# A change to a kernel

A Trainium2 kernel in raw Bass. Each change is traced through the code before it is run; then its result is given, and at the end why.

## The inputs

From the reference program:

~~~python
D_MODEL = 1024
BATCH = 1
SEQ = 128
DEPTH = 2
DEC_BATCH = 1
DEC_SEQ = 128
PAST_LEN = 128
GRID_W = 64
GLA_HEADS = 4
GLA_DK = 64
GLA_DV = 128
GLA_KEY = GLA_HEADS * GLA_DK
GLA_VAL = GLA_HEADS * GLA_DV
GLA_GATE_RANK = 16
GLA_GATE_NORM = 16.0
GLA_CHUNK = 64
CONV_CH = 256
CONV_WIDTH = 31
NA_HEADS = 4
NA_HD = 64
NA_DIM = NA_HEADS * NA_HD
NA_WIN_ROWS = 8
NA_WIN_COLS = 16
NA_QBLOCK = 16
NA_KBLOCK = NA_QBLOCK + NA_WIN_COLS
MIX_WIDTH = GLA_VAL + CONV_CH + NA_DIM
IN_SPLITS = (GLA_KEY, GLA_KEY, GLA_VAL, GLA_VAL, 2 * GLA_GATE_RANK, 2 * CONV_CH, NA_DIM, NA_DIM, NA_DIM)
IN_WIDTH = 2 * GLA_KEY + 2 * GLA_VAL + 2 * GLA_GATE_RANK + 2 * CONV_CH + 3 * NA_DIM
N_EXPERTS = 64
TOP_K = 8
N_GROUPS = 8
TOPK_GROUPS = 4
EXPERT_DIM = 256
SHARED_DIM = 256
ROUTED_SCALE = 2.5
MOE_BLOCK = 128
EPS = 1e-6
kernel_name = 'hybrid_gla_conv_natten_moe_diffusion_step'
~~~

The reference program's inputs, by name, type and shape:

~~~text
x_prompt: float32 [1, 128, 1024]
x_sample: float32 [1, 128, 1024]
state_gla: float32 [1, 2, 2, 4, 64, 128]
cache_na_k: float32 [1, 2, 4, 128, 64]
cache_na_v: float32 [1, 2, 4, 128, 64]
c: float32 [1, 1024]
c_ctx: float32 [1024]
w_ada: float32 [2, 1024, 6144]
b_ada: float32 [2, 6144]
norm_mix: float32 [2, 1024]
norm_ffn: float32 [2, 1024]
w_in: float32 [2, 1024, 2848]
gla_w_gate: float32 [2, 2, 16, 256]
gla_b_gate: float32 [2, 2, 256]
gla_out_norm: float32 [2, 128]
conv_dw: float32 [2, 31, 256]
conv_dw_b: float32 [2, 256]
conv_ln_g: float32 [2, 256]
conv_ln_b: float32 [2, 256]
conv_pw: float32 [2, 256, 256]
na_q_norm: float32 [2, 64]
na_k_norm: float32 [2, 64]
na_rpb: float32 [2, 4, 15, 31]
w_out: float32 [2, 1024, 1024]
router_w: float32 [2, 1024, 64]
router_bias: float32 [2, 64]
exp_w_gate: float32 [2, 64, 1024, 256]
exp_w_up: float32 [2, 64, 1024, 256]
exp_w_down: float32 [2, 64, 256, 1024]
sh_w_gate: float32 [2, 1024, 256]
sh_w_up: float32 [2, 1024, 256]
sh_w_down: float32 [2, 256, 1024]
~~~

## The kernel

This version passes the check below. Parts that the changes do not touch are left out, as marked.

~~~python
import concourse.bass as bass
from concourse import mybir
F32 = mybir.dt.float32
BF16 = mybir.dt.bfloat16
I32 = mybir.dt.int32
U16 = mybir.dt.uint16
ALU = mybir.AluOpType
ACT = mybir.ActivationFunctionType
AX = mybir.AxisListType
P = 128
D = 1024
KT = D // P
DEPTH = 2
STREAMS = 2
# ... lines 15 to 22 left out
GRID_W = 64
WIN_ROWS = 8
WIN_COLS = 16
RPB_COLS = 2 * WIN_COLS - 1
RPB_HEAD = (2 * WIN_ROWS - 1) * RPB_COLS
# ... lines 28 to 33 left out
FF = 256
ROUTED_SCALE = 2.5
EPS = 1e-6
LEVELS = 7
NEVER = -1e30
RSQRT_SEED = float(0x5F3759DF)
# ... lines 40 to 43 left out
ADA_CHUNKS = 12
ADA_FIRST = 4
# ... lines 46 to 49 left out
ADA_LATER = ADA_CHUNKS - ADA_FIRST
ADA_MADE = [ADA_CHUNKS] * (DEPTH - 1) + [ADA_LATER]
def chunk_list(ada_chunks):
# ... lines 53 to 58 stand in the diff
ADA_GLA = 5
UNITS_IN = [(I_CONV, 0, 2 * RANK, True, None)] + [(I_CONV, 2 * RANK + P * j, P, True, None) for j in range(4)]
# ... lines 61 to 73 left out
TILE = 32
HALVES, UNEVEN, FOUR = (2, 2), (3, 1), (1, 1, 1, 1)
WIDTHS = [HALVES, FOUR, (4,), UNEVEN, (2, 1, 1), HALVES, FOUR, UNEVEN, HALVES, HALVES, UNEVEN, FOUR, HALVES, UNEVEN,
          HALVES, FOUR, HALVES, UNEVEN, HALVES, UNEVEN, FOUR, HALVES, HALVES, UNEVEN, HALVES, FOUR]
PASSES = len(WIDTHS)
WIDE = [sum(ws.count(w) for ws in WIDTHS) for w in range(5)]
def placed():
    at = {w: sum(WIDE[w + 1:]) for w in range(1, 5)}
    experts = []
    for ws in WIDTHS:
        first = 0
        experts.append([])
        for w in ws:
            experts[-1].append((at[w], first, w))
            at[w] += 1
            first += w
    return experts
PLACED = placed()
LOADED = [(p, r) for p, experts in enumerate(PLACED) for r, first, w in experts]
# ... lines 93 to 106 stand in the diff
    pT_shown=1, pT_ready=1, pv_shown=1, cat_na=1, decay_shown=8, E_ready=8, X_ready=8, pair_shown=16,
    masked=8, o_shown=8, go_ready=2, goT_shown=2, g1_shown=4, g1_kept=4, h_shown=2, h_copied=2,
    cat_gla=2, st_pre=1, st_exp=1, kd_ready=1, st_shown=1, st_kept=1, mix_shown=4, x_mid=4, logits_shown=2,
    scored=2, g2_shown=1, g2_kept=1, hs1=2, hs2=2, hs3=2, ordered=1, tables_shown=1, tables_kept=1,
# ... lines 111 to 117 stand in the diff
    flat = rpb.rearrange("l h r c -> l (h r c)")
    first = head * RPB_HEAD + (WIN_ROWS - 2 + half) * RPB_COLS + (WIN_COLS - 1) - (GRID_W - 1)
    row = flat[layer, first:first + 1]
# ... lines 121 to 124 left out
def build(nc, A):
    def sb(name, shape, dt=F32):
# ... lines 127 to 131 left out
    current = [0]
    def past(name):
        return PER_LAYER[name] * current[0]
# ... lines 135 to 138 left out
    ada = store[:, 0:1536].rearrange("p (c n) -> p c n", c=ADA_CHUNKS)
# ... lines 140 to 142 left out
    gains = store[0:2 * KT, 2816:2944]
    bias_rows = store[0:4 * ADA_FIRST, 2944:3072]
# ... lines 145 to 161 left out
    pick = sb("pick", [P, 4, STREAMS, P])
# ... lines 163 to 210 left out
    X = hT[:, :, :].rearrange("p k n -> p (k n)").rearrange("p (b l n) -> p b l n", b=2, n=P)
# ... lines 212 to 215 left out
    g2 = cat[:, :, :].rearrange("p k n -> p (k n)").rearrange("p (s n) -> p s n", s=2)
    silu = v[:, 1, :].rearrange("p (s n) -> p s n", s=STREAMS)
    acts = kT[:, :, :]
    turn = v[:, 0, :]
# ... lines 220 to 223 left out
    hTf = hT[:, :, :].rearrange("p k n -> p (k n)")
    Y = hTf[:, D:2 * D]
# ... lines 226 to 228 left out
    S = tmf[:, 384:640].rearrange("p (s n) -> p s n", s=STREAMS)
# ... lines 230 to 253 left out
    ps = nc.alloc_psum_tensor("ps", [P, 8, 512], F32)
    def bank(b, lo=0, hi=512):
        return ps[:, b, lo:hi]
# ... lines 257 to 260 left out
    def steps_done(eng):
        eng.wait_ge(s["const_step"], const_steps[0])
    def keep(view, cond, fill, base, pattern, mult):
        step(nc.gpsimd.affine_select(out=view, in_=view, compare_op=cond, fill=fill, base=base,
                                     pattern=pattern, channel_multiplier=mult))
# ... lines 266 to 287 left out
    CONSTANTS = ((cs, 0.0), (ident, 0.0), (flip, 0.0), (pick, 0.0), (mf, 1.0), (mb, 1.0), (suf, 1.0), (maskf, 1.0),
# ... lines 289 to 292 left out
    def dma_in(eng, out, in_, sem):
        eng.dma_start(out, in_).then_inc(sem, 16)
# ... lines 295 to 297 left out
        earlier = sum(pre_slot(m) == pre_slot(n) for m in range(n + 1))
# ... lines 299 to 327 left out
    with nc.Block() as block:
        @block.sync
# ... lines 330 to 359 stand in the diff
                    if kind == "ada":
                        dma_in(sp, ada_weights(pre_slot(n)), ada_columns(layer, ADA_FIRST + m) if m < ADA_LATER else
                               ada_columns(layer + 1, m - ADA_LATER), sem)
                    elif kind == "in":
                        c0, cw = IN_CHUNKS[m]
                        dma_in(sp, slot[:, 0:KT * cw].rearrange("p (k n) -> p k n", k=KT),
                               A["w_in"][layer, :, c0:c0 + cw].rearrange("(k p) n -> p k n", p=P), sem)
                    elif kind == "out":
                        c0 = 512 * m
                        dma_in(sp, slot[:, 0:KT * 512].rearrange("p (k n) -> p k n", k=KT),
                               A["w_out"][layer, :, c0:c0 + 512].rearrange("(k p) n -> p k n", p=P), sem)
# ... lines 371 to 374 left out
                    if n == 1:
                        sp.wait_ge(s["const_set"], len(CONSTANTS))
# ... lines 377 to 397 left out
                    if n == PRE_SLOTS:
                        if layer:
                            experts_done(3)
                        else:
                            sp.wait_ge(s["first_done"], ADA_FIRST)
                        for half in range(2):
                            for hh in range(HEADS):
                                sp.dma_start(
                                    biasr[64 * half:64 * (half + 1), hh, :].rearrange("p (r k) -> p r k", k=GRID_W),
                                    rpb_window(A["na_rpb"], layer, hh, half)).then_inc(s["attn_in"], 16)
# ... lines 408 to 423 left out
                def down_free(k):
                    slot = expert_slot(k)
                    if k >= SLOTS:
                        sp.wait_ge(s["Y_shown"], past("Y_shown") + 2 * EXPERT_PASS[k - SLOTS] + 2)
# ... lines 428 to 431 left out
                for p in range(PASSES):
                    wave = [k for k in range(EXPERTS) if EXPERT_PASS[k] == p]
                    e = {}
                    for k in wave:
# ... lines 436 to 438 left out
                        load_gate_up(sp, expert_slot(k),
                                     [A[w][layer, bass.ds(e[k], 1)][0] for w in ("exp_w_gate", "exp_w_up")],
                                     gate_in[expert_slot(k)])
                    for k in wave:
# ... lines 443 to 452 stand in the diff
            nc.vector.tensor_scalar(r0, v, -0.5, None, ALU.mult)
            for _ in range(3):
# ... lines 455 to 460 stand in the diff
        N_IN, N_QK, N_CONV, N_GLA, N_FFN = 0, 1, 2, 3, 5
# ... lines 462 to 465 left out
        half_ss = sm[:, 228:232]
# ... lines 467 to 469 left out
        def decayed(eng, tt, g):
# ... lines 471 to 475 left out
            for lv in range(LEVELS):
                w = P >> (lv + 1)
                for part, src in ((0, (k_, q_)[dr]), (1, (q_, k_)[dr])):
                    views = [t.rearrange("p (b a r) -> p b a r", a=2, r=w)[:, :, part, :]
                             for t in (X[:, dr, lv, :], E[:, dr, lv, :], src)]
                    last = tt(*views, ALU.mult)
            if st == 1:
# ... lines 483 to 488 stand in the diff
            pe.wait_ge(s["c_step"], 1)
            def first_product(n):
# ... lines 491 to 499 stand in the diff
                def show(n, st, b):
                    for c in range(4):
                        last = mm(bank(b, P * c, P * (c + 1)), pick[:, c, st, :], ada[:, n, :], start=True, stop=True)
                    return last
                def modulation(k, b):
                    if k == 0:
                        pe.wait_ge(s["norm_in"], past("norm_in") + 48)
# ... lines 507 to 513 left out
                    last.then_inc(s["mod_shown"], 1)
                def turn_x(k, st):
                    pe.wait_ge(s["diag_ready"], past("diag_ready") + STREAMS * k + st + 1)
                    for kt in range(KT):
                        last = mm(bank(4 * st + kt // 4, P * (kt % 4), P * (kt % 4 + 1)), x[:, st, P * kt:P * (kt + 1)],
                                  diag[:, st, :], start=True, stop=True)
                        if kt % 4 == 3:
# ... lines 521 to 539 stand in the diff
                pe.wait_ge(s["hT_ready"], past("hT_ready") + 2 * STREAMS)
                def project(c, units=None):
                    mine = [u for u, unit in enumerate(UNITS_IN) if unit[0] == c]
                    for u in mine if units is None else mine[units]:
                        if u == mine[0]:
                            pre_loaded(pe, AT[current[0]]["in", c])
# ... lines 546 to 551 left out
                        for kt in range(KT):
                            if by_channel:
                                last = mm(ps[0:w, b, 0:STREAMS * P], wt[:, kt, :], hT[:, kt, :],
                                          start=(kt == 0), stop=(kt == KT - 1))
                            else:
# ... lines 557 to 562 stand in the diff
                for c in range(2):
                    last = nc.tensor.transpose(bank(5, 64 * c, 64 * c + R_END), vec[:, P * c:P * (c + 1)],
                                               ident[0:R_END, 0:R_END])
                last.then_inc(s["vec_shown"], 1)
                project(I_CONV, slice(4, 5))
                pe.wait_ge(s["proj_kept"], past("proj_kept") + 1)
# ... lines 569 to 575 stand in the diff
                pe.wait_ge(s["conv_ready"], past("conv_ready") + 1)
                for st in range(STREAMS):
                    for c in range(2):
                        at = 256 * st + P * c
                        last = nc.tensor.transpose(bank(4, at, at + P), cacc[:, c, st, :], ident[:])
# ... lines 581 to 583 left out
                for b, c0 in ((2, 0), (3, 256)):
                    for a in range(PAIRS):
                        for st in range(STREAMS):
                            at = 256 * a + P * st
# ... lines 588 to 594 left out
                for c in range(2):
                    for st in range(STREAMS):
                        at = 256 * c + P * st
# ... lines 598 to 601 left out
                pe.wait_ge(s["ada_kept"], past("ada_kept") + ADA_IN)
# ... lines 603 to 759 left out
                pe.wait_ge(s["mod_ready"], past("mod_ready") + 2)
# ... lines 761 to 813 left out
                def tiles(p):
                    k0 = EXPERT_PASS.index(p)
                    return [(TILE * (first + i), expert_slot(k0 + c))
                            for c, (r, first, w) in enumerate(PLACED[p]) for i in range(w)]
# ... lines 818 to 823 left out
                def turn_weights():
                    for st in range(STREAMS):
                        nc.tensor.transpose(bank(5, FF + P * st, FF + P * (st + 1)),
                                            S[:, st], ident[:])
                def turn_acts():
                    a_in = acts[:, 0, :].rearrange("t (p j) -> t j p", j=2)
# ... lines 830 to 843 stand in the diff
                    return last
                pe.wait_ge(s["G_ready"], past("G_ready") + 1)
# ... lines 846 to 853 left out
                pe.wait_ge(s["X_kept"], past("X_kept") + 1)
# ... lines 855 to 862 left out
                for p in range(PASSES):
# ... lines 864 to 867 left out
                    pe.wait_ge(s["X_kept"], past("X_kept") + 2 * p + 2)
                    gate_up_pass(q, tiles(p)).then_inc(s["gu_done"], 1)
                    if p:
                        pe.wait_ge(s["Y_kept"], past("Y_kept") + 2 * p)
                        scatter().then_inc(s["scattered"], 1)
# ... lines 873 to 882 left out
                    down_pass(tiles(p), 0).then_inc(s["Y_shown"], 1)
# ... lines 884 to 899 stand in the diff
                        tokens = pe.value_load(left_i[0:1, bass.ds(k, 1)], min_val=0, max_val=STREAMS * P)
                        for r in range(LEFT_ROUNDS):
                            m = k * LEFT_ROUNDS + r + 1
                            with pe.If(tokens > P * r):
# ... lines 904 to 914 left out
                                down_pass(left_tiles, 0).then_inc(s["left_Ys"], 1)
                                pe.wait_ge(s["left_Yk"], m * 2 - 1)
                                down_pass(left_tiles, 1).then_inc(s["left_Ys"], 1)
                                pe.wait_ge(s["left_Yk"], m * 2)
                                scatter().then_inc(s["left_done"], 1)
                                pe.wait_ge(s["left_done"], m + 1)
                                pe.sem_inc(s["left_over"], 1)
                            with pe.Else():
                                for name, n in (("left_Xs", 2), ("left_gu", 1), ("left_turned", 1), ("left_Ys", 2),
                                                ("left_done", 1)):
                                    pe.sem_inc(s[name], n)
        @block.scalar
        def _(act):
            act.wait_ge(s["c_loaded"], 32)
            nc.scalar.activation(craw[:, 1], craw[:, 0], ACT.Sigmoid).then_inc(s["c_sig"], 1)
# ... lines 930 to 937 stand in the diff
            def link(ins):
                count[0] += 1
                ins.then_inc(s["act_step"], 1)
                act.wait_ge(s["act_step"], count[0])
            for layer in range(DEPTH):
                current[0] = layer
                def two(b):
                    return ps[:, b:b + 2, :].rearrange("p b n -> p (b n)")
                def keep_hT(k, st):
                    act.wait_ge(s["hT_shown"], past("hT_shown") + 2 * (STREAMS * k + st) + 1)
                    act.wait_ge(s["mod_ready"], past("mod_ready") + k + 1)
                    for kt in range(KT // 2):
                        last = nc.scalar.activation(hT[:, kt, P * st:P * (st + 1)], bank(4 * st, P * kt, P * (kt + 1)),
# ... lines 951 to 966 stand in the diff
                    c, c0, w, by_channel, st = UNITS_IN[u]
# ... lines 968 to 989 left out
                act.wait_ge(s["vec_shown"], past("vec_shown") + 1)
                nc.scalar.copy(vecT[:], bank(5, 0, 2 * 64).rearrange("p (c r) -> p c r", c=2)[:, :, 0:R_END])\
                  .then_inc(s["vec_ready"], 1)
                kept(4)
                for st2 in range(STREAMS):
# ... lines 995 to 997 left out
                    link(nc.scalar.activation(z, z, ACT.Exp, scale=-1.0))
                    nc.scalar.activation(z, z, ACT.Ln, bias=1.0).then_inc(s["la_log"], 1)
# ... lines 1000 to 1006 stand in the diff
                nc.scalar.mul(qnT, bank(2).rearrange("p (a n) -> p a n", a=2), vecT[:, 0, R_QN:R_QN + 1])
# ... lines 1008 to 1010 left out
                keep_ada(2)
                act.wait_ge(s["convB_shown"], past("convB_shown") + 1)
                for c in range(2):
                    y = cacc[:, c, :, :].rearrange("p s t -> p (s t)")
                    nc.scalar.activation(y, bank(5, 256 * c, 256 * (c + 1)), ACT.Identity,
                                         scale=vecT[:, c, R_LNG:R_LNG + 1], bias=vecT[:, c, R_LNB:R_LNB + 1])\
# ... lines 1017 to 1020 left out
                for st in range(STREAMS):
                    act.wait_ge(s["max_ready"], past("max_ready") + st + 1)
                    for e in range(2):
                        for a in range(PAIRS):
# ... lines 1025 to 1027 left out
                            last = nc.scalar.activation((p0, p1)[st][:, i, :], scores_in, ACT.Exp,
                                                        bias=mx[:, 4 * st + i:4 * st + i + 1],
                                                        accum_out=p_sum[:, 4 * st + i:4 * st + i + 1])
# ... lines 1031 to 1036 left out
                nc.scalar.copy(pT, ps[:, 1:4, :].rearrange("p b (i n) -> p (b i) n", n=P)).then_inc(s["pT_ready"], 1)
                keep_ada(3)
                for g in range(8):
# ... lines 1040 to 1053 left out
                    if g == ADA_LATER - ADA_GLA + 1:
                        act.wait_ge(s["ada_kept"], past("ada_kept") + ADA_LATER)
# ... lines 1056 to 1062 left out
                nc.scalar.copy(hflat[0:DK, 0:1024], ps[0:DK, 0:2, :].rearrange("p b n -> p (b n)")).then_inc(s["st_kept"], 1)
# ... lines 1064 to 1071 left out
                def squares(st, half):
                    act.wait_ge(s["x_mid"], past("x_mid") + 2 * st + half + 1)
                    u = 2 * st + half
                    nc.scalar.activation(g1[u], x[:, st, 512 * half:512 * (half + 1)], ACT.Square,
                                         accum_out=half_ss[:, u:u + 1]).then_inc(s["square_done"], 1)
# ... lines 1077 to 1131 left out
                for p in range(PASSES):
                    act.wait_ge(s["gu_done"], past("gu_done") + p + 1)
                    act.wait_ge(s["sh_act"], past("sh_act") + STREAMS)
                    nc.scalar.activation(silu[:, 0, :], bank(4, 0, FF), ACT.Silu).then_inc(s["silu_done"], 1)
                    act.wait_ge(s["turned"], past("turned") + p + 1)
                    nc.scalar.copy(turn, bank(5)).then_inc(s["turn_kept"], 1)
                    if p + 1 < PASSES:
                        for half in range(2):
                            act.wait_ge(s["X_shown"], past("X_shown") + 2 * p + 3 + half)
                            keep_X(1 - p % 2, half).then_inc(s["X_kept"], 1)
# ... lines 1142 to 1144 left out
                with act.If(left_any > 0):
                    with act.Fori(0, EXPERTS) as k:
                        tokens = act.value_load(left_i[0:1, bass.ds(k, 1)], min_val=0, max_val=STREAMS * P)
                        for r in range(LEFT_ROUNDS):
                            m = k * LEFT_ROUNDS + r + 1
                            with act.If(tokens > P * r):
# ... lines 1151 to 1161 left out
                                nc.scalar.activation(silu[:, 0, :], bank(4, 0, FF), ACT.Silu).then_inc(s["left_silu"], 1)
                                act.wait_ge(s["left_turned"], m)
                                nc.scalar.copy(turn, bank(5)).then_inc(s["left_kept"], 1)
                                act.wait_ge(s["left_done"], m + 1)
                                act.sem_inc(s["left_over"], 1)
                            with act.Else():
                                for name, n in (("left_Xk", 2), ("left_silu", 1), ("left_kept", 1)):
                                    act.sem_inc(s[name], n)
                                if r == 0:
                                    act.sem_inc(s["left_in"], 48)
        @block.vector
        def _(dve):
            for t, val in CONSTANTS:
                nc.vector.memset(t[:], val).then_inc(s["const_set"], 1)
            dve.wait_ge(s["c_sig"], 1)
            dve.wait_ge(s["const_set"], 1)
# ... lines 1178 to 1180 left out
            def link(ins):
                count[0] += 1
                ins.then_inc(s["dve_step"], 1)
                dve.wait_ge(s["dve_step"], count[0])
            for layer in range(DEPTH):
                current[0] = layer
                tt, ts, stt = nc.vector.tensor_tensor, nc.vector.tensor_scalar, nc.vector.scalar_tensor_tensor
                def two(b):
                    return ps[:, b:b + 2, :].rearrange("p b n -> p (b n)")
                tmflat = tm[:].rearrange("p l n -> p (l n)")
                def scale_shift(k, b):
                    dve.wait_ge(s["mod_shown"], past("mod_shown") + k + 1)
# ... lines 1193 to 1197 left out
                    nc.vector.tensor_copy(mod_shift, shown[:, 1]).then_inc(s["mod_ready"], 1)
                def diagonal(st, r):
                    ts(diag[:, st, :], ident[:], r, None, ALU.mult).then_inc(s["diag_ready"], 1)
                def keep_hT(k, st):
                    dve.wait_ge(s["hT_shown"], past("hT_shown") + 2 * (STREAMS * k + st) + 2)
                    dve.wait_ge(s["mod_ready"], past("mod_ready") + k + 1)
                    for kt in range(KT // 2, KT):
                        at = P * (kt - KT // 2)
                        last = ts(hT[:, kt, P * st:P * (st + 1)], bank(4 * st + 1, at, at + P), mod_scale[:, kt, st:st + 1],
                                  mod_shift[:, kt, st:st + 1], ALU.mult, ALU.add)
                    last.then_inc(s["hT_ready"], 1)
# ... lines 1209 to 1221 stand in the diff
                for st in range(STREAMS):
# ... lines 1223 to 1230 left out
                dve.wait_ge(s["vec_ready"], past("vec_ready") + 1)
# ... lines 1232 to 1282 left out
                def combine(g):
# ... lines 1284 to 1287 left out
                    def shown(lv):
                        at = P * (lv % 4)
# ... lines 1290 to 1308 left out
                dve.wait_ge(s["matrices"], 1)
# ... lines 1310 to 1328 left out
                def mixed(st, half):
# ... lines 1330 to 1332 left out
                    link(tt(g1[u], g1[u], bank(MIX_BANKS[2 * half + st]), ALU.mult))
# ... lines 1334 to 1343 stand in the diff
                scale_shift(1, G1_BANKS[0])
# ... lines 1345 to 1385 left out
                def rest(part, kept, left):
                    for st in range(STREAMS):
                        dve.wait_ge(s[kept], past(kept) + st + 1)
                        tt(h_by_k[:, st], h_by_k[:, st], hs[:, part, st], ALU.subtract).then_inc(s[left], 1)
# ... lines 1390 to 1406 left out
                nc.vector.tensor_copy(order_i, ps[0:EXPERTS, 2, 256:256 + EXPERTS]).then_inc(s["order_ready"], 1)
# ... lines 1408 to 1444 left out
                for st in range(STREAMS):
                    dve.wait_ge(s["sh_silu"], past("sh_silu") + st + 1)
                    tt(acts[:, st, :], silu[:, st, :], bank(4 + st, FF, 2 * FF), ALU.mult).then_inc(s["sh_act"], 1)
                dve.wait_ge(s["sh_turned"], past("sh_turned") + STREAMS)
                for p in range(PASSES):
                    dve.wait_ge(s["silu_done"], past("silu_done") + p + 1)
                    tt(acts[:, 0, :], silu[:, 0, :], bank(4, FF, 2 * FF), ALU.mult).then_inc(s["act_done"], 1)
                    dve.wait_ge(s["Y_shown"], past("Y_shown") + 2 * p + 1)
                    nc.vector.tensor_copy(Y[:, 0:512], bank(7)).then_inc(s["Y_kept"], 1)
                    if p + 1 < PASSES:
                        dve.wait_ge(s["G_ready"], past("G_ready") + p + 2)
                        weigh(G[(p + 1) % 2], p + 1).then_inc(s["S_ready"], 1)
                    if p + 2 < PASSES:
# ... lines 1458 to 1464 stand in the diff
                with dve.If(left_any > 0):
# ... lines 1466 to 1468 left out
                    with dve.Fori(0, EXPERTS) as k:
                        tokens = dve.value_load(left_i[0:1, bass.ds(k, 1)], min_val=0, max_val=STREAMS * P)
                        for r in range(LEFT_ROUNDS):
                            m = k * LEFT_ROUNDS + r + 1
                            with dve.If(tokens > P * r):
# ... lines 1474 to 1481 left out
                                tt(acts[:, 0, :], silu[:, 0, :], bank(4, FF, 2 * FF), ALU.mult).then_inc(s["left_act"], 1)
                                for half in range(2):
                                    dve.wait_ge(s["left_Ys"], m * 2 - 1 + half)
                                    nc.vector.tensor_copy(Y[:, 512 * half:512 * (half + 1)], bank(7))\
                                      .then_inc(s["left_Yk"], 1)
                                dve.wait_ge(s["left_done"], m + 1)
                                dve.sem_inc(s["left_over"], 1)
                            with dve.Else():
# ... lines 1490 to 1513 stand in the diff
            keep(suf[:, 1, :], ALU.is_ge, 0.0, -1, [[1, P]], -1)
            step(nc.gpsimd.memset(maskf[:, LEVELS, :], 0.0))
            rows = [maskr[64 * half:64 * half + 64, :].rearrange("p (r k) -> p r k", k=GRID_W) for half in range(2)]
            for half in range(2):
                steps_done(pool)
                keep(rows[half][:, :, 0:48], ALU.is_ge, NEVER, -(GRID_W - 1 - 8), [[0, 2], [1, 48]], 1)
# ... lines 1520 to 1528 stand in the diff
                keep(rows[half][:, :, 16:64], ALU.is_ge, NEVER, GRID_W - 1 + 7 - 16, [[0, 2], [-1, 48]], -1)
            steps_done(pool)
            pool.sem_inc(s["built"], 1)
            for layer in range(DEPTH):
                current[0] = layer
                if layer == 0:
# ... lines 1535 to 1561 left out
                    pool.sem_inc(s["matrices"], 1)
# ... lines 1563 to 1584 left out
                if layer:
                    pool.sem_clear(left_range)
                    pool.sem_inc(s["left_clear"], 1)
# ... lines 1588 to 1603 left out
    for name, shape in _OUTS:
# ... lines 1605 to 1608 left out
~~~

## The check

Each version is built for the chip and then run in the instruction-level simulator with its race detector on. The run must end, and the outputs must be finite and agree with the reference within bounds. A version can fail by a data race, a semaphore race, a deadlock, NaN or inf, wrong values, a read of memory that it has not written, or a refusal by the build. The simulator fills memory that was never written with NaN and refuses most reads of bytes that still belong to an earlier tile. The race detector takes semaphore waits and drains, with what follows from them, as order. Queue order serves between TensorE's matmuls and transposes, except in the row-tile case below; on another engine it does not order a compute instruction's write after an earlier compute instruction's read, whatever the distance. It also counts as data races, when nothing orders them, two engines on one PSUM bank and 32-partition quadrant, reads included; two matmuls from different row tiles of one tiling mode into one bank and quadrant; and two Pool instructions in which different Q7 cores both read or both write the same 16 partitions, the cores being counted from each operand's start partition. A wait on an engine's compute instruction covers its earlier compute instructions. Most reads of SBUF or PSUM bytes last written under another tensor's name are refused, padding included.

## Change 1, to the kernel above

~~~diff
--- before.py
+++ after.py
@@ -53,6 +53,9 @@
     chunks = [("in", I_CONV), ("in", I_NAX), ("ada", 0), ("in", I_QK), ("ada", 1), ("in", I_V), ("ada", 2), ("in", I_GG)]
     return chunks + [("ada", m) for m in range(3, ada_chunks)] + [("out", half) for half in range(OUT_CHUNKS)] + [("shared", 0)]
 CHUNKS = [chunk_list(ada_chunks) for ada_chunks in ADA_MADE]
+for later in CHUNKS[1:]:
+    later.remove(("ada", 0))
+    later.insert(0, ("ada", 0))
 AT = [{chunk: n for n, chunk in enumerate(chunks)} for chunks in CHUNKS]
 PRE = [len(chunks) for chunks in CHUNKS]
 ADA_IN = 3
@@ -93,14 +96,16 @@
 EXPERT_PASS = [p for p, r in LOADED]
 assert sorted(r for p, r in LOADED) == list(range(EXPERTS)) and all(sum(ws) == P // TILE for ws in WIDTHS)
 LEFT_ROUNDS = 2
+QUARTERS = ((0, 0), (1, 0), (0, 1), (1, 1))
+Y_BANKS = (7, 6)
 R_DW, R_DWB, R_LNG, R_LNB, R_ON, R_QN, R_KN, R_END = 0, 31, 32, 33, 34, 35, 36, 37
 LASTING = """left_clear stored const_step x_loaded c_sig c_step y_out c_loaded const_set first_in0 first_in1 first_in2 first_in3
-first_done first_kept matrices built x_done act_step dve_step""".split()
+first_done first_kept matrices turners built x_done act_step dve_step""".split()
 PER_LAYER = dict(
     chunk_in0=16 * 7, chunk_in1=16 * 6, chunk_in2=16 * 6, small_in=288, vec_in=128, norm_in=48, attn_in=160,
     shared_in=48, gate_in0=416, gate_in1=384, gate_in2=416, gate_in3=416, gate_in4=416, down_in0=208,
     down_in1=192, down_in2=208, down_in3=208, down_in4=208, ada_done=12, ada_kept=12, bias_in=64,
-    square_done=5, mod_shown=2, mod_ready=2, diag_ready=4, hT_shown=8, hT_ready=8, vec_shown=1, vec_ready=1,
+    square_done=8, mod_shown=2, mod_ready=2, diag_ready=4, hT_shown=8, hT_ready=8, vec_shown=1, vec_ready=1,
     proj_done=17, proj_kept=17, z_shown=2, la_log=2, la_ready=2, conv_sig=2, tap=62, conv_ready=1,
     convT_shown=1, ctok_ready=1, convB_shown=1, conv_neg=2, cact_ready=1, pw_shown=1, cat_conv=1, nq_ready=1,
     kco_ready=1, nT_shown=1, nT_ready=1, bias_ready=1, scores_shown=2, max_ready=2, p_exp=2, p_ready=1,
@@ -111,7 +116,7 @@
     order_shown=1, sorted_shown=1, order_ready=1, rest1=2, rest2=2, chosen_ready=1, counted=1, places=1,
     sh_gu=2, sh_silu=2, sh_act=2, sh_turned=2, sh_kept=2, sh_done=2, G_ready=26, S_ready=26, X_shown=52,
     X_kept=52, gu_done=26, silu_done=26, act_done=26, turned=26, turn_kept=26, Y_shown=52, Y_kept=52,
-    prompt_done=1, scattered=26,)
+    summed=4, scattered=25,)
 LEFT = """left_in left_base left_hot left_G left_Xs left_Xk left_gu left_silu left_act left_turned left_kept left_Ys
 left_Yk left_done left_over""".split()
 def rpb_window(rpb, layer, head, half):
@@ -330,30 +335,33 @@
         def _(sp):
             sp.dma_start(craw[:, 0, 0, :], A["c_ctx"].rearrange("(p k) -> p k", k=KT)).then_inc(s["c_loaded"], 16)
             sp.dma_start(craw[:, 0, 1, :], A["c"][0].rearrange("(p k) -> p k", k=KT)).then_inc(s["c_loaded"], 16)
+            for st, name in ((0, "x_prompt"), (1, "x_sample")):
+                sp.dma_start(x[:, st, :], A[name][0]).then_inc(s["x_loaded"], 16)
             for n in range(ADA_FIRST):
                 sp.dma_start(ada_weights(n), ada_columns(0, n)).then_inc(first_in[n], 16)
-                if n == 1:
-                    for st, name in ((0, "x_prompt"), (1, "x_sample")):
-                        sp.dma_start(x[:, st, :], A[name][0]).then_inc(s["x_loaded"], 16)
             for layer in range(DEPTH):
                 current[0] = layer
                 def experts_done(slot):
                     k = max(k for k in range(EXPERTS) if expert_slot(k) == slot)
                     sp.wait_ge(s["Y_shown"], past("Y_shown") - PER_LAYER["Y_shown"] + 2 * EXPERT_PASS[k] + 2)
-                if layer:
-                    experts_done(4)
-                dma_in(sp, bias_rows, A["b_ada"][layer, 0:4 * P * ADA_FIRST].rearrange("(r n) -> r n", n=P), s["norm_in"])
-                for i, name in enumerate(("norm_mix", "norm_ffn")):
-                    dma_in(sp, gains[KT * i:KT * (i + 1), :], A[name][layer].rearrange("(k n) -> k n", k=KT), s["norm_in"])
+                def rows_in():
+                    dma_in(sp, bias_rows, A["b_ada"][layer, 0:4 * P * ADA_FIRST].rearrange("(r n) -> r n", n=P), s["norm_in"])
+                    for i, name in enumerate(("norm_mix", "norm_ffn")):
+                        dma_in(sp, gains[KT * i:KT * (i + 1), :], A[name][layer].rearrange("(k n) -> k n", k=KT), s["norm_in"])
+                if layer == 0:
+                    rows_in()
                 for n in range(PRE[layer]):
                     if n < PRE_SLOTS and layer == 0:
                         sp.wait_ge(s["first_done"], pre_slot(n) + 1)
                     elif n < PRE_SLOTS:
                         experts_done(pre_slot(n))
                         if pre_slot(n) == 0:
-                            sp.wait_ge(s["x_done"], STREAMS * layer)
+                            sp.wait_ge(s["x_done"], len(QUARTERS) * layer)
                     if n >= PRE_SLOTS:
                         chunk_used(sp, n - PRE_SLOTS)
+                    if n == 1 and layer:
+                        experts_done(4)
+                        rows_in()
                     slot = ring[:, pre_slot(n), :]
                     sem = chunk_in[pre_slot(n)]
                     kind, m = CHUNKS[layer][n]
@@ -443,10 +451,11 @@
                         down_free(k)
                         load_down(sp, expert_slot(k), A["exp_w_down"][layer, bass.ds(e[k], 1)][0],
                                   down_in[expert_slot(k)])
-            sp.wait_ge(s["x_done"], STREAMS * DEPTH)
-            sp.dma_start(A["y_prompt"][0], x[:, 0, :]).then_inc(s["y_out"], 16)
-            sp.dma_start(A["y_sample"][0], x[:, 1, :]).then_inc(s["y_out"], 16)
-            sp.wait_ge(s["y_out"], 32)
+            for u, (st, half) in enumerate(QUARTERS):
+                sp.wait_ge(s["x_done"], len(QUARTERS) * (DEPTH - 1) + u + 1)
+                cols = slice(512 * half, 512 * (half + 1))
+                sp.dma_start(A[("y_prompt", "y_sample")[st]][0][:, cols], x[:, st, cols]).then_inc(s["y_out"], 16)
+            sp.wait_ge(s["y_out"], 16 * len(QUARTERS))
         def rsqrt_dve(link, ss, v, r0, t, r, scale):
             link(nc.vector.tensor_scalar(v, ss, scale, EPS, ALU.mult, ALU.add))
             link(nc.vector.tensor_scalar(r.bitcast(I32), v.bitcast(I32), -0.5, RSQRT_SEED, ALU.mult, ALU.add))
@@ -455,6 +464,18 @@
                 link(nc.vector.tensor_tensor(t, r, r, ALU.mult))
                 link(nc.vector.tensor_tensor(t, t, r0, ALU.mult))
                 link(nc.vector.scalar_tensor_tensor(out=r, in0=t, scalar=1.5, in1=r, op0=ALU.add, op1=ALU.mult))
+        def rsqrt_columns(link, ss, v, r0, t, r, scale):
+            columns = [tuple(a[:, i:i + 1] for a in (r0, t, r)) for i in range(r.shape[-1])]
+            link(nc.vector.tensor_scalar(v, ss, scale, EPS, ALU.mult, ALU.add))
+            nc.vector.tensor_scalar(r.bitcast(I32), v.bitcast(I32), -0.5, RSQRT_SEED, ALU.mult, ALU.add)
+            link(nc.vector.tensor_scalar(r0, v, -0.5, None, ALU.mult))
+            for _ in range(3):
+                for r0_, t_, r_ in columns:
+                    last = nc.vector.scalar_tensor_tensor(out=t_, in0=r_, scalar=r0_, in1=r_, op0=ALU.mult, op1=ALU.mult)
+                link(last)
+                for r0_, t_, r_ in columns:
+                    last = nc.vector.scalar_tensor_tensor(out=r_, in0=t_, scalar=1.5, in1=r_, op0=ALU.add, op1=ALU.mult)
+                link(last)
         def numbers(k, part):
             at, n = ((0, 2), (20, 16), (10, 2), (100, 4), (120, 4), (140, 2))[k]
             return sm[:, at + n * part:at + n * (part + 1)]
@@ -483,6 +504,8 @@
                 last = tt(qd[:, a, dr, :], E[:, dr, LEVELS, :], q_, ALU.mult)
             last.then_inc(s["X_ready"], 1)
         def ada_bank(m):
+            if current[0] and m == 0:
+                return bank(7, 0, P)
             return bank(0 if m < ADA_IN else 5 if m == ADA_IN else 3, 0, P)
         @block.tensor
         def _(pe):
@@ -491,9 +514,7 @@
                 pe.wait_ge(first_in[n], 16)
                 ada_product(ada_weights(n), bank(FIRST_BANKS[n], 0, P)).then_inc(s["first_done"], 1)
             first_product(0)
-            first_product(1)
-            pe.wait_ge(s["built"], 1)
-            pe.wait_ge(s["const_set"], len(CONSTANTS))
+            pe.wait_ge(s["turners"], 1)
             for layer in range(DEPTH):
                 current[0] = layer
                 mm = nc.tensor.matmul
@@ -521,19 +542,23 @@
                             last.then_inc(s["hT_shown"], 1)
                 def ada_step(m):
                     pre_loaded(pe, AT[current[0]]["ada", m])
-                    if m == 0:
+                    if m == current[0]:
                         pe.wait_ge(s["la_ready"], past("la_ready") + STREAMS)
-                    elif m != ADA_IN:
+                    elif m and m != ADA_IN:
                         pe.wait_ge(s["ada_kept"], past("ada_kept") + m)
                     ada_product(ada_weights(pre_slot(AT[current[0]]["ada", m])), ada_bank(m)).then_inc(s["ada_done"], 1)
                 if layer == 0:
                     for st in range(STREAMS):
                         turn_x(0, st)
+                    first_product(1)
                     first_product(2)
                     first_product(3)
+                    pe.wait_ge(s["built"], 1)
+                    pe.wait_ge(s["const_set"], len(CONSTANTS))
                     pe.wait_ge(s["first_kept"], ADA_FIRST)
                     modulation(0, 6)
                 else:
+                    ada_step(0)
                     modulation(0, 6)
                     for st in range(STREAMS):
                         turn_x(0, st)
@@ -557,6 +582,8 @@
                                 last = mm(bank(b, 0, w), hT[:, kt, P * st:P * (st + 1)], wt[:, kt, :],
                                           start=(kt == 0), stop=(kt == KT - 1))
                         last.then_inc(s["proj_done"], 1)
+                if layer:
+                    pe.wait_ge(s["ada_kept"], past("ada_kept") + 1)
                 project(I_CONV, slice(0, 4))
                 pe.wait_ge(s["small_in"], past("small_in") + 16 * N_SMALL)
                 pe.wait_ge(s["vec_in"], past("vec_in") + 16 * N_VEC)
@@ -569,7 +596,8 @@
                 for st2 in range(STREAMS):
                     mm(bank(st2), lrT[:, P * st2:P * (st2 + 1)], wg[:], start=True, stop=True).then_inc(s["z_shown"], 1)
                 project(I_NAX)
-                ada_step(0)
+                if layer == 0:
+                    ada_step(0)
                 project(I_QK)
                 ada_step(1)
                 pe.wait_ge(s["vec_ready"], past("vec_ready") + 1)
@@ -830,14 +858,14 @@
                     for j in range(2):
                         last = nc.tensor.transpose(bank(5, P * j, P * (j + 1)), a_in[:, j, :], ident[:])
                     return last
-                def down_pass(tiles, half):
+                def down_pass(tiles, half, y_bank=Y_BANKS[0]):
                     for j in range(2):
                         for first, slot in tiles:
-                            last = mm(ps[first:first + TILE, 7, :], turn[:, P * j + first:P * j + first + TILE],
+                            last = mm(ps[first:first + TILE, y_bank, :], turn[:, P * j + first:P * j + first + TILE],
                                       down(slot, j, half), start=(j == 0), stop=(j == 1))
                     return last
-                def scatter(streams=range(STREAMS)):
-                    for st in streams:
+                def scatter():
+                    for st in range(STREAMS):
                         for half in range(2):
                             last = mm(bank(2 * st + half), turn[:, FF + P * st:FF + P * (st + 1)],
                                       Y[:, 512 * half:512 * (half + 1)], start=False, stop=False, skip_group_check=True)
@@ -884,16 +912,22 @@
                     if p + 1 < PASSES:
                         pe.wait_ge(s["X_kept"], past("X_kept") + 2 * p + 3)
                         gather(6, G[1 - q], 1).then_inc(s["X_shown"], 1)
-                    pe.wait_ge(s["Y_kept"], past("Y_kept") + 2 * p + 1)
-                    down_pass(tiles(p), 1).then_inc(s["Y_shown"], 1)
-                pe.wait_ge(s["Y_kept"], past("Y_kept") + 2 * PASSES)
-                scatter((0,)).then_inc(s["prompt_done"], 1)
-                scatter((1,)).then_inc(s["scattered"], 1)
+                    if p + 1 < PASSES:
+                        pe.wait_ge(s["Y_kept"], past("Y_kept") + 2 * p + 1)
+                        down_pass(tiles(p), 1).then_inc(s["Y_shown"], 1)
+                    else:
+                        pe.wait_ge(s["X_kept"], past("X_kept") + 2 * PASSES)
+                        down_pass(tiles(p), 1, Y_BANKS[1]).then_inc(s["Y_shown"], 1)
+                for u, (st, half) in enumerate(QUARTERS):
+                    pe.wait_ge(s["Y_kept"], past("Y_kept") + 2 * PASSES - 1 + half)
+                    last = mm(bank(2 * st + half), turn[:, FF + P * st:FF + P * (st + 1)],
+                              Y[:, 512 * half:512 * (half + 1)], start=False, stop=False, skip_group_check=True)
+                    last.then_inc(s["summed"], 1)
                 if layer:
                     pe.wait_ge(s["left_clear"], layer)
                 left_any = pe.value_load(any_left_i[0:1, 0:1], min_val=0, max_val=STREAMS * P)
                 with pe.If(left_any > 0):
-                    pe.wait_ge(s["scattered"], past("scattered") + PASSES)
+                    pe.wait_ge(s["summed"], past("summed") + len(QUARTERS))
                     pe.sem_inc(s["left_done"], 1)
                     left_tiles = [(TILE * i, 0) for i in range(P // TILE)]
                     with pe.Fori(0, EXPERTS) as k:
@@ -930,8 +964,6 @@
             def first_kept(n):
                 act.wait_ge(s["first_done"], n + 1)
                 nc.scalar.copy(ada[:, n, :], bank(FIRST_BANKS[n], 0, P)).then_inc(s["first_kept"], 1)
-            first_kept(0)
-            first_kept(1)
             act.wait_ge(s["x_loaded"], 32)
             act.wait_ge(s["const_set"], len(CONSTANTS))
             count = [0]
@@ -951,16 +983,20 @@
                                                     ACT.Identity, scale=mod_scale[:, kt, st:st + 1],
                                                     bias=mod_shift[:, kt, st:st + 1])
                     last.then_inc(s["hT_ready"], 1)
-                if layer:
-                    act.wait_ge(s["x_done"], STREAMS * (layer - 1) + 1)
-                nc.scalar.activation(hTf[:, 0:D], x[:, 0, :], ACT.Square, accum_out=numbers(N_IN, 0)[:, 0:1])\
-                  .then_inc(s["square_done"], 1)
+                for u, (st, half) in enumerate(QUARTERS):
+                    if layer:
+                        act.wait_ge(s["x_done"], len(QUARTERS) * (layer - 1) + u + 1)
+                    at = 2 * st + half
+                    nc.scalar.activation(hTf[:, 512 * u:512 * (u + 1)], x[:, st, 512 * half:512 * (half + 1)], ACT.Square,
+                                         accum_out=half_ss[:, at:at + 1]).then_inc(s["square_done"], 1)
                 def keep_ada(m):
                     act.wait_ge(s["ada_done"], past("ada_done") + m + 1)
                     nc.scalar.copy(ada[:, (ADA_FIRST + m) % ADA_CHUNKS, :], ada_bank(m)).then_inc(s["ada_kept"], 1)
                 if layer == 0:
-                    first_kept(2)
-                    first_kept(3)
+                    for n in range(ADA_FIRST):
+                        first_kept(n)
+                else:
+                    keep_ada(0)
                 for st in range(STREAMS):
                     keep_hT(0, st)
                 def kept(u):
@@ -1000,7 +1036,8 @@
                 act.wait_ge(s["proj_kept"], past("proj_kept") + 5)
                 nc.scalar.activation(csig, ci[:, 2:4, :], ACT.Sigmoid).then_inc(s["conv_sig"], 1)
                 kept_all(I_NAX)
-                keep_ada(0)
+                if layer == 0:
+                    keep_ada(0)
                 kept_all(I_QK)
                 keep_ada(1)
                 act.wait_ge(s["nT_shown"], past("nT_shown") + 1)
@@ -1209,13 +1246,14 @@
                 if layer == 0:
                     dve.wait_ge(s["x_loaded"], 32)
                     dve.wait_ge(s["const_set"], len(CONSTANTS))
+                    dve.wait_ge(s["turners"], 1)
+                dve.wait_ge(s["square_done"], past("square_done") + len(QUARTERS))
+                link(tt(numbers(N_IN, 0), half_ss[:, 0:4:2], half_ss[:, 1:4:2], ALU.add))
+                rsqrt_columns(link, *[numbers(N_IN, j) for j in range(5)], 1.0 / D)
+                for st in range(STREAMS):
+                    diagonal(st, numbers(N_IN, 4)[:, st:st + 1])
+                if layer == 0:
                     dve.wait_ge(s["built"], 1)
-                link(tt(hTf[:, D:2 * D], x[:, 1, :], x[:, 1, :], ALU.mult))
-                link(nc.vector.tensor_reduce(numbers(N_IN, 0)[:, 1:2], hTf[:, D:2 * D], AX.X, ALU.add))
-                dve.wait_ge(s["square_done"], past("square_done") + 1)
-                rsqrt_dve(link, *[numbers(N_IN, j) for j in range(5)], 1.0 / D)
-                for st in range(STREAMS):
-                    diagonal(st, numbers(N_IN, 4)[:, st:st + 1])
                 scale_shift(0, 6)
                 for st in range(STREAMS):
                     keep_hT(0, st)
@@ -1334,10 +1372,10 @@
                     xs = x[:, st, 512 * half:512 * (half + 1)]
                     tt(xs, xs, g1[u], ALU.add).then_inc(s["x_mid"], 1)
                 def inverse_root(st):
-                    dve.wait_ge(s["square_done"], past("square_done") + 1 + 2 * (st + 1))
+                    dve.wait_ge(s["square_done"], past("square_done") + len(QUARTERS) + 2 * (st + 1))
                     n = [numbers(N_FFN, j)[:, st:st + 1] for j in range(5)]
                     link(tt(n[0], half_ss[:, 2 * st:2 * st + 1], half_ss[:, 2 * st + 1:2 * st + 2], ALU.add))
-                    rsqrt_dve(link, *n, 1.0 / D)
+                    rsqrt_columns(link, *n, 1.0 / D)
                     diagonal(st, n[4])
                 for half in range(2):
                     mixed(0, half)
@@ -1458,7 +1496,7 @@
                         dve.wait_ge(s["S_ready"], past("S_ready") + p + 1)
                         onehot(G[p % 2], p + 2).then_inc(s["G_ready"], 1)
                     dve.wait_ge(s["Y_shown"], past("Y_shown") + 2 * p + 2)
-                    nc.vector.tensor_copy(Y[:, 512:1024], bank(7)).then_inc(s["Y_kept"], 1)
+                    nc.vector.tensor_copy(Y[:, 512:1024], bank(Y_BANKS[p + 1 == PASSES])).then_inc(s["Y_kept"], 1)
                 if layer:
                     dve.wait_ge(s["left_clear"], layer)
                 left_any = dve.value_load(any_left_i[0:1, 0:1], min_val=0, max_val=STREAMS * P)
@@ -1490,24 +1528,30 @@
                                 for name, n in (("left_hot", 1), ("left_G", 1), ("left_act", 1), ("left_Yk", 2)):
                                     dve.sem_inc(s[name], n)
                     dve.wait_ge(s["left_done"], LEFT_ROUNDS * EXPERTS + 1)
-                for st in range(STREAMS):
-                    if st == 0:
-                        dve.wait_ge(s["prompt_done"], past("prompt_done") + 1)
-                    else:
-                        dve.wait_ge(s["scattered"], past("scattered") + PASSES)
-                    link(tt(tmflat, two(2 * st), g2[:, st, :], ALU.mult))
-                    tt(x[:, st, :], x[:, st, :], tmflat, ALU.add).then_inc(s["x_done"], 1)
-                    dve.wait_ge(s["x_done"], STREAMS * layer + st + 1)
+                for u, (st, half) in enumerate(QUARTERS):
+                    dve.wait_ge(s["summed"], past("summed") + u + 1)
+                    cols = slice(512 * half, 512 * (half + 1))
+                    part = tmflat[:, 512 * (u % 2):512 * (u % 2 + 1)]
+                    link(tt(part, bank(2 * st + half), g2[:, st, cols], ALU.mult))
+                    tt(x[:, st, cols], x[:, st, cols], part, ALU.add).then_inc(s["x_done"], 1)
+                    dve.wait_ge(s["x_done"], len(QUARTERS) * layer + u + 1)
         @block.gpsimd
         def _(pool):
             number(wanted[:], [[1, LEFT_ROUNDS * P]])
             number(expert_no[:], [[0, EXPERTS]], mult=1)
-            pool.wait_ge(s["const_set"], len(CONSTANTS))
+            pool.wait_ge(s["const_set"], 4)
             keep(ident[:], ALU.not_equal, 1.0, 0, [[-1, P]], 1)
             keep(flip[:], ALU.not_equal, 1.0, -(P - 1), [[1, P]], 1)
             for c in range(4):
                 for st in range(STREAMS):
                     keep(pick[:, c, st, :], ALU.not_equal, 1.0, -(32 * c + st), [[0, P]], 1)
+            steps_done(pool)
+            for c in range(4):
+                for st in range(STREAMS):
+                    keep(pick[:, c, st, :], ALU.not_equal, 1.0, -(32 * c + 2), [[0, P]], 1)
+            steps_done(pool)
+            pool.sem_inc(s["turners"], 1)
+            pool.wait_ge(s["const_set"], len(CONSTANTS))
             keep(mf[:, LEVELS, :], ALU.is_ge, 0.0, 0, [[1, P]], -1)
             keep(mb[:, LEVELS, :], ALU.is_ge, 0.0, 0, [[-1, P]], 1)
             keep(suf[:, 0, :], ALU.is_ge, 0.0, -1, [[-1, P]], 1)
@@ -1520,9 +1564,6 @@
             steps_done(pool)
             keep(tri8[:], ALU.is_ge, 0.0, -1, [[1, GROUPS], [-1, GROUPS]], 0)
             steps_done(pool)
-            for c in range(4):
-                for st in range(STREAMS):
-                    keep(pick[:, c, st, :], ALU.not_equal, 1.0, -(32 * c + 2), [[0, P]], 1)
             keep(maskf[:, LEVELS, :], ALU.not_equal, 2.0, 0, [[-1, P]], 1)
             for half in range(2):
                 steps_done(pool)
~~~

### Trace

1. Hunks in order.
 - `CHUNKS[1:]` moves ("ada", 0) to the front.
 - `QUARTERS`, `Y_BANKS` and `turners` are new; `square_done` becomes 8, `summed=4` replaces `prompt_done`, `scattered` becomes 25.
 - SP loads x before the first ada weights; in layer 1 `rows_in` moves to n == 1; outputs leave by quarters.
 - `rsqrt_columns` is added.
 - `ada_bank(0)` of layer 1 is bank 7.
 - PE waits for `turners`; first products 1 to 3 follow `turn_x`; layer 1 runs `ada_step(0)` first.
 - The last down pass uses bank 6; the last scatter becomes four quarters.
 - ACT squares four quarters into `hTf` and `half_ss`; DVE sums them.
 - DVE adds to x by quarters.
 - Pool waits for four constants, finishes both `pick` passes, then increments `turners`.

2. Pool start. Does `const_set` of 4 cover what is edited? `CONSTANTS` begins cs, ident, flip, pick, and DVE increments once per memset in that order, so 4 covers ident, flip and pick. The second `pick` pass follows `steps_done`. mf, mb, suf and maskf wait for the full count. The removed `pick` loop took no wait with it: the `steps_done` after `tri8` still stands before the maskf edit. `turners` follows a `steps_done`.

3. Who needs what before `built`? DVE's `diagonal` reads ident after `turners`. PE's `turn_x` reads x and diag after `diag_ready`, which follows `x_loaded` and `square_done`. `modulation` reads `pick` after `built`. DVE takes `built` before `scale_shift`. Nothing else printed falls in the gap.

4. Layer 0 progress. Pool needs four memsets; ACT needs `x_loaded` 32 and `const_set`, then squares without PE. DVE gets `square_done` 4 and writes diag; PE turns x, makes products 1 to 3, and waits for `first_kept` 4. ACT makes those four copies before `keep_hT`. SP waits for `first_done` per slot, which PE reaches without any `chunk_in` load. No cycle.

5. Banks of the first products. Formerly `square_done` followed `first_kept(0)` and `(1)` on ACT, so diag implied those copies; that order is gone. Would `turn_x`, in banks 0, 1, 4 and 5, overwrite product 0? `FIRST_BANKS` is left out. Products 2 and 3 already followed `turn_x` with no wait for `keep_hT`, so their banks lie outside those four. For 0 and 1 the printed lines do not decide; no printed line shows a clash.

6. `rsqrt_columns`. Is r read before it lands? The unlinked write of r is followed by a linked r0, whose wait covers it. Each loop writes t columns from r and r0, links, then writes r columns from t and links. Within one group the columns are disjoint, and writes over earlier reads always have a link between them. The form (r·r0)·r, then (t+1.5)·r, equals the old algebra. The scalars are [P, 1] fp32 in the same tensor, legal for VectorE.

7. Squares. u = 0..3 is (0,0), (1,0), (0,1), (1,1), with columns `at` = 0, 2, 1, 3 of `half_ss`. DVE adds columns 0,2 to 1,3: stream sums. Count: 4 here and 4 in `squares`, total 8; `inverse_root` waits past + 4 + 2(st+1), so 6 then 8. ACT's later `half_ss` writes follow `x_mid`, which DVE issues after its read.

8. Can layer 1's scratch hit Y? `Y = hTf[:, D:2 * D]`; u=2 writes 1024:1536, which is Y's first half, read by sums u=0 and 1. ACT waits for `x_done` 3, DVE had waited for `summed` 3. u=3 writes 1536:2048 after `x_done` 4, hence `summed` 4. u=0 and 1 write the lower half after `x_done` 1, behind all gathers and gate passes on PE and behind the left-over loop. This holds.

9. Last pass, p = 25. First half goes to bank 7, `Y_shown` 51. The second half goes to bank 6 after `X_kept` 52 = 2 + 25·2, so the last gather has left bank 6. DVE's index is `Y_BANKS[True]` = 6. Sums wait for `Y_kept` 51, 51, 52, 52. Banks are 0, 2, 1, 3, and DVE reads bank 0 after `summed` 1 while PE writes bank 2: separate banks, as the Trainium skill's PSUM page asks. `scattered` gets 25 increments, p = 1..25, matching.

10. DVE quarters. `part` alternates halves of `tmflat`; each product is linked, and `x_done` is waited before the next quarter, so reuse at u+2 is ordered. Layer 1 ends at `x_done` 8; SP waits 5, 6, 7, 8, and `y_out` 64 is 16·4. The left-over branch on PE waits for `summed` 4, and DVE's quarters stand after that branch.

11. Layer 1's early ada. `ada_step(0)` has no wait before bank 7 beyond `pre_loaded`: `0 == 1` fails and `elif m` fails. Is bank 7 still read? Its last reader is DVE's copy at `Y_kept` 51, which PE awaited at u=0; in the left-over loop PE awaits `left_Yk`. ACT's copy waits for `ada_done` 13, and PE waits for `ada_kept` 13 before projecting. m=1 then takes the `la_ready` wait for bank 0, since `m == current[0]`. Between, `modulation(0, 6)` and `turn_x` run; the latter uses 0, 1, 4 and 5. Modulation's write lines are left out; bank 6 is its argument.

12. SP order in layer 1. n=0 (ada 0, slot 1) waits for `experts_done`, and n=2 (slot 0) for `x_done` 4 too, all reachable. n=1 waits for slot 4 and issues `rows_in`; PE needs `norm_in` only after ada 0 is loaded. Conv is now chunk 1, awaited at n=4 rather than 3, which is later, so no load ahead of it is delayed into a cycle. `ada[:, 4]` is rewritten by ACT after `ada_done`, behind PE's old reads.

13. Weighing. No printed line yields a fault. The riskiest new access is ACT's square scratch over Y, closed by `x_done` u+1 on top of `summed` u+1. What remains open is the unprinted `FIRST_BANKS` and modulation's bank extent. The forecast is a pass.

Verdict before the run: it passes the check (chance of passing: 80 in 100).

### Result

The version passed the check. It also gave the right result on a Trainium2 chip.

## Why change 1 passed

A near version failed with a data race:

~~~text
PsumBankConflict: PSUM bank conflict (core 0): PE WRITE(ps) and the earlier Activation READ(ps) both use PSUM bank 5, partitions 0-31, and nothing orders them: the earlier instruction is Activation instruction #233 and engine PE is only synchronized with Activation instructions through #232.
Prior Instruction I-12104 : ACT TensorCopy wait:S[ada_done]>=13 out=[dt.float32@store_set+512:[[5632, 128], [1, 128]]] in=[dt.float32@ps_set+2560:[[4096, 128], [1, 128]]]  update:S[ada_kept]++1
[cut]
~~~

From that version to this one:

~~~diff
--- before.py
+++ after.py
@@ -506,5 +506,5 @@
         def ada_bank(m):
             if current[0] and m == 0:
-                return bank(5, 0, P)
+                return bank(7, 0, P)
             return bank(0 if m < ADA_IN else 5 if m == ADA_IN else 3, 0, P)
         @block.tensor
@@ -583,7 +583,7 @@
                                           start=(kt == 0), stop=(kt == KT - 1))
                         last.then_inc(s["proj_done"], 1)
-                project(I_CONV, slice(0, 4))
                 if layer:
                     pe.wait_ge(s["ada_kept"], past("ada_kept") + 1)
+                project(I_CONV, slice(0, 4))
                 pe.wait_ge(s["small_in"], past("small_in") + 16 * N_SMALL)
                 pe.wait_ge(s["vec_in"], past("vec_in") + 16 * N_VEC)
~~~

In layer 1 `ada_step(0)` now runs before `modulation(0, 6)` and `turn_x`, and nothing on PE waits for ACT's copy of its product before `turn_x` writes. `turn_x` fills `bank(4 * st + kt // 4, ...)`: banks 0 and 1, then 4 and 5. The line that keeps this right is `return bank(7, 0, P)`, a bank that `turn_x` never writes.

Bank 7 is free at that point. Its last reader is DVE's copy under `Y_kept`, which PE awaited before the first sum. ACT copies the product in `keep_ada(0)` before its `keep_hT` calls, so PE's `hT_ready` wait already covers that copy before any projection.

The near version had `return bank(5, 0, P)`. Its message names ACT's copy waiting for `ada_done` 13, read from `ps_set+2560`, which is 5 × 512. PE was synchronized only through ACT instruction #232, likely the fourth square, reached through DVE's `diag_ready`; the copy is #233. The PE write is likely `turn_x(0, 1)`, kt 4 to 7: a projection would come after the full `hT_ready` count, which lies beyond #233.

The rule, that two engines on one bank and quadrant need an order, is in the message and in the Trainium skill's PSUM page.

The trace in hindsight. The forecast was right. Step 11 decided it: it followed bank 7 from its last reader, the copy at `Y_kept` 51, through `ada_kept` 13, and noted that `turn_x` "uses 0, 1, 4 and 5", which is the conflict of the near version. It did not say that `hT_ready` already covers ACT's copy before projecting.

Recounted and holding: `square_done` 4 + 4 = 8, sums waiting for `Y_kept` 51, 51, 52, 52, `scattered` 25, `x_done` 5 to 8 in layer 1, `y_out` 64.

Step 5 rested on the left-out `FIRST_BANKS`, and step 11 on the left-out modulation lines. The pass shows no conflict there on the simulated run, and the chip run gave the right result.

To carry over. When a matmul is moved ahead of others on the same queue, list every PSUM bank that PE writes between it and the first wait covering its evacuation. Unless the read that evacuates it also waits for those later writes, or they fall in other 32-partition quadrants, its bank must be none of those, and in any case the bank's previous reader in the quadrants that it writes must already be ordered before it.
